# A change to a kernel

A Trainium2 kernel in raw Bass. Each change is traced through the code before it is run; then its result is given, and at the end why.

## The inputs

From the reference program:

~~~python
D_MODEL = 1024
BATCH = 1
SEQ = 256
DEPTH = 2
CTX_LEN = 256
GRID_W = 64
N_HEADS = 16
HEAD_DIM = D_MODEL // N_HEADS
D_FF = 2816
N_MIXERS = 2
NA_KH_MAX = 8
NA_KW = 16
NA_QC = 16
NA_KBW = 2 * NA_KW
CONV_W = 3
ROPE_BASE = 10000.0
N_MOD = 9
N_NA_LAYERS = (DEPTH + N_MIXERS - 1) // N_MIXERS
N_CONV_LAYERS = DEPTH // N_MIXERS
DN_ALPHA = (2.0 * DEPTH) ** 0.25
DN_BETA = (8.0 * DEPTH) ** -0.25
LN_EPS = 1e-6
N_META = 16
CHUNK = 128
PAD = CHUNK
ROPE_THETA = 10000.0
EPS = 1e-6
LB_FLOOR = 1e-30
RET_HEADS = 4
RET_DK = 128
RET_DV = 256
HG_HEADS = 8
HG_DK = 128
HG_DV = 128
DA_HEADS = 8
DA_DH = 64
DA_DV = 2 * DA_DH
N_BRANCH = 3
BRANCH_WIDTH = 1024
Q_BLOCK = 128
MASK_VALUE = -1e30
RET_QK_W = RET_HEADS * RET_DK
RET_V_W = RET_HEADS * RET_DV
HG_K_W = HG_HEADS * HG_DK
HG_V_W = HG_HEADS * HG_DV
DA_QK_W = DA_HEADS * 2 * DA_DH
DA_V_W = DA_HEADS * DA_DV
IN_WIDTH = sum(IN_SPLITS)
F32 = jnp.float32
_drawn_inputs = setup_inputs
def setup_inputs(seed=0):
    out = dict(first_inputs(seed))
    for name, value in second_inputs(seed + 1).items():
        if name != "x":
            out[name + "_2"] = value
    return out
def setup_inputs(seed=0):
    import zlib
    import numpy as np
    out = dict(_drawn_inputs(seed))
    spreads = {}
    factors = {'na_rpb': 26.951,
     'hg_lb_2': 13.119,
     'da_subln_g_2': 4.827,
     'norm_ffn_g_2': 2.842,
     'ffn_conv_b_2': 5.51,
     'norm_final_g_2': 8.114}
    for name, (base, spread) in spreads.items():
        noise = np.random.default_rng([zlib.crc32(name.encode()), seed]).standard_normal(out[name].shape)
        drawn = base * np.exp(spread * noise) if base else spread * noise
        out[name] = jnp.asarray(drawn.astype(out[name].dtype))
    for name, factor in factors.items():
        out[name] = (out[name] * factor).astype(out[name].dtype)
    return out
~~~

## The kernel

This version passes the check below. Parts that the changes do not touch are left out, as marked.

~~~python
from contextlib import ExitStack
import math
import numpy as np
import concourse.bass as bass
from concourse import mybir
F32 = mybir.dt.float32
F32R = mybir.dt.float32r
I32 = mybir.dt.int32
ALU = mybir.AluOpType
ACT = mybir.ActivationFunctionType
AX = mybir.AxisListType
P = 128
D = 1024
KT = D // P
F = 2816
FT = F // P
SEQ = 256
CTX = 256
N_META = 16
T1 = SEQ + CTX
T2 = N_META + SEQ
DEPTH = 2
PW = 512
UW = 256
NSLOT = 4
SHALLOW = ((0, 4), (4, 4))
DEEP = ((0, 4), (4, 4), (8, 4), (12, 4), (16, 3), (19, 3))
# ... lines 28 to 34 stand in the diff
HH = 8
DH = 8
ALPHA = (2.0 * DEPTH) ** 0.25
EPS = 1e-6
IN_W = 13312
TURN = 4
CHUNKS = ((0, 128), (128, 128), (256, 16))
LEVELS = (1, 2, 4, 8, 16, 32, 64)
NEG = -1e30
COLS = {}
_at = 0
for _name, _n in (("c", 2 * KT), ("ada_b", DEPTH * 9 * KT), ("ln_g", DEPTH * 3 * KT), ("ln_b", DEPTH * 3 * KT),
                  ("mix_g", DEPTH * KT), ("ffn_g", DEPTH * KT), ("final_g", KT), ("sc_w", 3 * KT),
                  ("conv_w", DEPTH * 3 * 2 * FT), ("conv_b", DEPTH * 2 * FT), ("hg_lb", DEPTH * KT),
                  ("subln", DEPTH), ("lam", DEPTH * 4)):
    COLS[_name] = _at
    _at += _n
NCOL = _at
C1 = {"ident": 0, "rot": 128, "cos": 256, "sin": 512, "colmask": 768, "fold": 832}
# ... lines 54 to 84 left out
def second_constants():
# ... lines 86 to 99 left out
    reset = np.ones(T2, np.float32)
    reset[[t0 for t0, _ in CHUNKS]] = 0.0
# ... lines 102 to 110 left out
def gemm_steps(w):
    steps = []
    def add(name, units, src, layer=0, t0=0, T=SEQ, kch=SHALLOW, unroll=False):
# ... lines 114 to 127 left out
    for layer in range(DEPTH):
# ... lines 129 to 149 left out
    for layer in range(DEPTH):
        w_in = w["w_in_2"][layer]
        for n, kinds in enumerate(((("store", 4, 0, 0), ("store", 4, 1024, 8), ("gate", 4, 2048, 16)),
# ... lines 153 to 164 left out
            add("mgate", 4, plain(w_in, 10240 + n * D), layer, T=T2)
            steps[-1]["n"] = n
            steps[-1]["begun"] = 2
            add("branch", 4, plain(w["w_branch_2"][layer, n]), layer, T=T2)
# ... lines 169 to 176 left out
    for s in steps:
        s["U0"], s["S0"] = U, S
# ... lines 179 to 181 left out
def part_hosts():
    return [S0 + x * n // parts for S0, n, parts in ADA_HOSTS for x in range(parts)]
HOST = part_hosts()
def ada_parts(S):
    return [A for A in range(ADA_PARTS) if HOST[A] == S] if isinstance(S, int) else ()
def turn_host(t):
    return HOST[4 * TURN * t - 1]
RPB_W = 128
def two_block_kernel(nc, w, tokens, meta, cols_d, const1_d, const2_d, rpb_d, rpb_skew, out_d):
    steps, n_chunks = gemm_steps(w)
    ctx = ExitStack()
    with ctx:
        def sem(name):
            return ctx.enter_context(nc.semaphore(name))
# ... lines 196 to 206 left out
        R = Region(base)
# ... lines 208 to 215 left out
        ones = R.take("ones", [P, P])
# ... lines 217 to 219 left out
        RS = R.take("RS", [P, 2, T1])
# ... lines 221 to 258 left out
        NT = Region(A4.at - 4 * (NH * 6 * GRID_W + CTX) - 4 * KT * T1)
        SB = NT.take("SB", [P, 4, T1])
        PT = NT.take("PT", [P, 4, T1])
# ... lines 262 to 268 left out
        B = Region(common_end)
        H = B.take("H", [P, KT, T2])
# ... lines 271 to 281 left out
        EX = B.take("EX", [P, KT, T2])
        MI = B.take("MI", [P, 24, T2])
        MJ = B.take("MJ", [P, 8, T2])
        MG = B.take("MG", [P, 8, T2])
        assert B.at <= arena - 4 * NC2 - 96
        QB = Region(oh_at).take("QB", [P, KT, T2])
# ... lines 288 to 299 left out
        TN = Region(b_inner).take("TN", [P, KT, T2])
        PS = ctx.enter_context(nc.psum_tensor("PS", [P, 8, PW], F32))
# ... lines 302 to 313 left out
        s_free = sem("units_evacuated")
# ... lines 315 to 331 left out
        s_rdev = sem("rdev_ready")
# ... lines 333 to 337 left out
        ACTS = {"glu": 1, "cgate": 1, "gate": 1, "forget": 2, "mgate": 1, "conv": 3}
# ... lines 339 to 351 left out
        def ahead(s, i, p):
            nch = len(s["kch"])
            for c in range(nch):
                S = s["S0"] + 2 * nch * i + nch * p + c + NSLOT
# ... lines 356 to 382 left out
        def unit_of(S):
            s = next(s for s in reversed(steps) if s["S0"] <= S)
            return s["U0"] + (S - s["S0"]) // len(s["kch"])
# ... lines 386 to 388 left out
        for A in range(ADA_PARTS):
            before = previous(A)
            due = HOST[before] + 4 if before is not None else {PSG: 47, PRS: 47, TAIL: 71}.get(part_slot[A], 1)
            issue.append(max([due] + issue[-1:]))
        assert all(at <= HOST[A] + 4 for A, at in enumerate(issue))
# ... lines 394 to 396 left out
        def col(name, n=0, w=1):
            return cols[:, bass.ds(COLS[name] + n, w)]
        def flat(ap):
            return ap.rearrange("p a t -> p (a t)")
        def bc(ap, n):
            return bass.AP(ap.tensor, ap.offset, [ap.ap[0], [0, n], *ap.ap[1:]])
        def sm(name, c=0):
            names = ("ag", "ag_", "gate", "gate_", "xg", "xb", "ab", "ab_", "lbm0", "lbm1", "olb0", "olb1",
                     "sub", "lam", "t0", "t1", "t2", "t3")
            at = names.index(name + "_" * c) * KT
            return small[:, at:at + KT]
        def smcol(name, n, c=0, w=1):
            names = ("ag", "ag_", "gate", "gate_", "xg", "xb", "ab", "ab_", "lbm0", "lbm1", "olb0", "olb1",
                     "sub", "lam", "t0", "t1", "t2", "t3")
            return small[:, bass.ds(names.index(name + "_" * c) * KT + n, w)]
        turns_done, pairs_done = [0], [0]
        SUM_BANK, VAR_BANK, COL_BANK, ROW_BANK = 4, 5, 5, 6
        def bank(p, j, n=1):
            return PS[:, 2 * p + j:2 * p + j + n, :]
        def ones_pair(b, src, T, v):
# ... lines 417 to 422 stand in the diff
            for k in range(n):
                last = nc.tensor.matmul(dst, ones[:], src[:, k, :], start=(k == 0), stop=(k == n - 1))
            return last
        def merge_room(n, u):
            if n == 0:
                return MG[:, 2 * u:2 * u + 2, :]
            if n == 2:
                return GR[:, 2 * u:2 * u + 2, :]
            return GR1[:, 2 * u:2 * u + 2, :] if u < 3 else GR2[:, :, :]
        def early_bank(n, u):
            return ((4, 6), (6, 6), (0, 2))[n][u]
        def gate_room(s, n):
            if s["name"] == "gate" and s["tile"] == 16:
                return MI[:, bass.ds(16 + n, 2), :]
            return MG[:, bass.ds(n, 2), :]
        s_nvt = sem("na_values_transposed")
        s_nvc = sem("na_values_copied")
        s_nrot = sem("na_rotated")
        s_nrc = sem("na_rope_cosine_parts")
        s_nr1 = sem("na_sin_part")
        s_nr2 = sem("na_roped")
        s_ns = sem("na_scores")
        s_nm = sem("na_biased_and_max")
        s_ne = sem("na_exp")
        s_nr = sem("na_sum_inverse")
        s_nw = sem("na_even_probs")
# ... lines 449 to 454 stand in the diff
        s_vt = sem("values_transposed")
        s_vc = sem("values_copied")
        s_rot = sem("rotated")
        s_rope1 = sem("sin_part")
        s_rope2 = sem("roped")
        s_dec = sem("decay_ready")
        s_ropec = sem("rope_cosine_parts")
        s_rs = sem("ret_scores")
        s_rd = sem("ret_scores_decayed")
        s_lamp = sem("lambda_products")
        s_lams = sem("lambda_sums")
        s_lame = sem("lambda_exps")
        s_ds = sem("da_scores")
        s_dx = sem("da_masked_and_max")
        s_de = sem("da_exp")
        s_dw = sem("da_weights")
        s_dt = sem("da_weights_transposed")
        s_dp = sem("da_values_summed")
# ... lines 473 to 499 left out
        s_rrd = sem("rms_rdev")
        s_modd_final = sem("rms_scaled_final")
        s_rmod = sem("rms_scaled")
# ... lines 503 to 505 left out
        ident = con1[:, 0:P]
# ... lines 507 to 524 left out
        def pair_rdev(n, v):
            if n == 0:
                return bc(MJ[:, v, :], 2)
# ... lines 528 to 542 left out
        def tail_high(act, layer, n, v):
            act.wait_ge(s_ot, pair_first(layer, n) + v + 1)
            nc.scalar.copy(OH[:, 2 * v:2 * v + 2, :], EX[:, 2 * v:2 * v + 2, :]).then_inc(s_oth, 1)
# ... lines 546 to 558 left out
        def values_pe(pe, s, n):
# ... lines 560 to 565 left out
            for f in range(KT):
                last = nc.tensor.transpose(PS[0:wd, 4 + f // 4, (f % 4) * P:(f % 4 + 1) * P],
                                           src[:, f, t0:t0 + wd], ident)
            last.then_inc(s_vt, 1)
        def values_act(act, s, n):
            t0, wd = CHUNKS[n]
            act.wait_ge(s_vt, 3 * (3 * s["layer"] + s["values"]) + n + 1)
            nc.scalar.copy(VT[0:wd, n, :].rearrange("p (a t) -> p a t", a=2), PS[0:wd, 4:6, :]).then_inc(s_vc, 1)
# ... lines 574 to 602 left out
        def ret_pe(pe, layer, U_end, early):
            pe.wait_ge(s_free, U_end + 2)
# ... lines 605 to 693 left out
        def lambda_pe(pe, layer):
            pe.wait_ge(s_lamp, layer + 1)
            nc.tensor.matmul(PS[:, 6, 0:2], ones[:], sm("t0")[:, 0:2], start=True, stop=True).then_inc(s_lams, 1)
# ... lines 697 to 703 left out
        def lambda_dve(dve, link, layer):
# ... lines 705 to 708 left out
            link(nc.vector.tensor_scalar(sm("sub")[:, 0:1], col("subln", layer), 1.0 - lambda_init, None, ALU.mult))
        def da_pe(pe, s, U_end, early):
            layer = s["layer"]
            pe.wait_ge(s_free, U_end + 2)
            u0, hh0 = DU * layer, tail_first(layer, 2)
            rope_pe(pe, s, (14, 15), U_end + 2)
# ... lines 715 to 765 left out
        def da_act(act, layer, early_split, early_gate):
            u0, hh0 = DU * layer, tail_first(layer, 2)
            for t in range(DU + 8):
                if 5 <= t < DU + 5:
# ... lines 770 to 781 left out
                    last = nc.scalar.copy(wt[:, 0:full * P].rearrange("p (c t) -> p c t", c=full)[:, :, 0:wd],
                                          PS[:, 4, 0:full * P].rearrange("p (c t) -> p c t", c=full)[:, :, 0:wd])
                    if n == 2:
                        last = nc.scalar.copy(wt[0:N_META, 2 * P:2 * P + wd], PS[0:N_META, 4, 2 * P:2 * P + wd])
# ... lines 786 to 796 left out
                if t >= 7 and (t - 7) % 3 == 2:
                    h = (t - 7) // 3
                    act.wait_ge(s_o, hh0 + h + 1)
                    nc.scalar.copy(EX[:, h, :], PS[:, 5 + h % 2, 0:T2])
# ... lines 801 to 810 left out
                if t >= 8 and (t - 8) % 3 == 2:
                    h = (t - 8) // 3
                    act.wait_ge(s_oms, hh0 + h + 1)
                    nc.scalar.copy(MI[:, 16 + h, :], PS[:, 7, 0:T2]).then_inc(s_osum, 1)
# ... lines 815 to 871 left out
        Q_, CBT, K_ = MI[:, 0:8, :], MI[:, 8:16, :], MI[:, 16:24, :]
# ... lines 873 to 918 left out
        def hg_pe(pe, layer, U_end, early):
            pe.wait_ge(s_free, U_end + 2)
# ... lines 921 to 935 left out
            for n in range(2):
                for h in range(HH):
                    last = nc.tensor.transpose(PS[:, 2 * n + h // 4, (h % 4) * P:(h % 4 + 1) * P],
                                               K_[:, h, n * P:(n + 1) * P], ident)
# ... lines 940 to 950 left out
            def outs(v):
                if v == 3:
                    pe.wait_ge(s_free, U_end + 4)
# ... lines 954 to 963 left out
            def square_sums(v):
                pe.wait_ge(s_osq, u0 + v + 1)
                for x in range(2):
                    last = nc.tensor.matmul(PS[:, hg_out_bank(v) + x, 0:T2], ones[:], QB[:, 2 * v + x, :],
# ... lines 968 to 994 left out
        def hg_act(act, layer, early_split, early_gate):
# ... lines 996 to 1004 left out
            for n in range(2):
                act.wait_ge(s_ht, t + LEVEL_PE + n + 1)
                nc.scalar.copy(KDT[:, n, :].rearrange("p (a t) -> p a t", a=2),
# ... lines 1008 to 1023 left out
        def hg_pool_first(pool, layer, U_end):
            pool.wait_ge(s_free, U_end + 2)
            nc.gpsimd.memset(AM[:], 0.0).then_inc(s_hp, 1)
            left_exponents(pool, layer, 0)
        def left_exponents(pool, layer, n):
# ... lines 1029 to 1034 left out
            left, _, _ = halves((EX, MJ)[n % 2][:], LEVELS[n])
            cl, _, ref = halves(CBT, LEVELS[n])
# ... lines 1037 to 1075 left out
        def right_exponents(dve, layer, n):
# ... lines 1077 to 1082 left out
            _, er, _ = halves((EX, MJ)[n % 2][:], LEVELS[n])
            _, cr, ref = halves(CBT, LEVELS[n])
            nc.vector.tensor_tensor(er, cr, ref, ALU.subtract).then_inc(s_hr, 1)
        def level_operands(dve, layer, n):
            s = LEVELS[n]
            el, er, _ = halves((EX, MJ)[n % 2][:], s)
            kl, _, _ = halves(K_, s)
            _, qr, _ = halves(Q_, s)
            bl, br, _ = halves((QB, QB1)[n % 2][:], s)
# ... lines 1092 to 1096 left out
        def hg_dve(dve, link, layer, early_split, early_gate):
            t, d, a, p = HT * layer, HDV * layer, HAC * layer, HPO * layer
            def pick_scores():
# ... lines 1100 to 1102 left out
                for c, (t0, wd) in enumerate(CHUNKS):
                    mask = con2[0:wd, m:m + wd].bitcast(I32)
                    if c < 2:
                        for g in range(2):
                            last = nc.vector.copy_predicated(AM[:, 4 * g:4 * g + 4, t0:t0 + wd], bc(mask, 4),
                                                             PS[:, 2 * c + g, :].rearrange("p (h t) -> p h t", h=4))
                    else:
                        last = nc.vector.copy_predicated(AM[0:wd, :, t0:t0 + wd], bc(mask, HH),
                                                         PS[0:wd, 4, 0:HH * wd].rearrange("p (h t) -> p h t", h=HH))
                last.then_inc(s_hk, 1)
            def pick_level(n, c):
# ... lines 1114 to 1120 left out
                for t0, wd, src in parts:
                    src = src.rearrange("p a (h t) -> p (a h) t", t=wd)
                    mask = con2[0:wd, m:m + wd].bitcast(I32)
                    last = nc.vector.copy_predicated(right_half(AM[0:wd, :, t0:t0 + wd], s),
                                                     bc(right_half(mask, s), HH), right_half(src, s))
# ... lines 1126 to 1180 left out
        NU = 4 * KT
# ... lines 1182 to 1194 left out
        def na_values_pe(pe, h):
# ... lines 1196 to 1200 left out
            for f in range(4):
                last = nc.tensor.transpose(PS[:, SUM_BANK, f * P:(f + 1) * P], NVT[:, 4 * a + f, n * P:(n + 1) * P],
                                           ident)
            last.then_inc(s_nvt, 1)
        def na_values_act(act, h):
            n, a = divmod(h, 2)
            act.wait_ge(s_nvt, h + 1)
            nc.scalar.copy(NV[:, n, a * PW:(a + 1) * PW], PS[:, SUM_BANK, :]).then_inc(s_nvc, 1)
        def na_rope_dve(dve, i):
            sin = bc(con1[:, C1["sin"]:C1["sin"] + SEQ], 2)
            x, rot = na_tiles(i), RS[:, i % 2, :].rearrange("p (a t) -> p a t", a=2)
            dve.wait_ge(s_nrot, i + 1)
            nc.vector.tensor_tensor(rot, PS[:, COL_BANK, :].rearrange("p (a t) -> p a t", a=2), sin,
                                    ALU.mult).then_inc(s_nr1, 1)
            dve.wait_ge(s_nr1, i + 1)
            dve.wait_ge(s_nrc, i + 1)
            nc.vector.tensor_tensor(x, x, rot, ALU.add).then_inc(s_nr2, 1)
        def na_bias_dve(dve, heads):
            dve.wait_ge(s_bias, 16 * 12)
            tb = TB[:, heads, :, :].rearrange("p h j c -> p (h j) c")
            colmask = con1[:, C1["colmask"]:C1["colmask"] + GRID_W]
            nc.vector.tensor_tensor(tb, tb, bc(colmask, 6 * (heads.stop - heads.start)), ALU.add)
        def na_pe(pe, U_end):
            pe.wait_ge(s_free, U_end + 2)
            pe.wait_ge(s_mod, ADA // TURN)
# ... lines 1226 to 1231 stand in the diff
                    if j >= 2:
                        pe.wait_ge(s_nm, 2 * j - 2)
                    for hl in range(2):
# ... lines 1235 to 1244 stand in the diff
                        for hl in range(2):
                            last = nc.tensor.matmul(PS[64 * hl:64 * hl + 64, 6 + hp % 2, qt * P:(qt + 1) * P],
                                                    NV[:, c, (2 * hp + hl) * HD:(2 * hp + hl + 1) * HD],
# ... lines 1248 to 1262 stand in the diff
            return SB[:, u % 6, :] if u % 6 < 4 else SB2[:, u % 6 - 4, :]
        def na_act(act):
            act.wait_ge(s_lb, 1)
            e = small[:, 15 * KT:17 * KT]
            nc.scalar.activation(e, e, ACT.Exp).then_inc(s_lbe, 1)
# ... lines 1268 to 1277 stand in the diff
                    nc.scalar.activation(sb(u), sb(u), ACT.Exp, bias=nst[:, u % 6, 0:1], scale=-1.0,
                                         accum_out=nst[:, u % 6, 1:2]).then_inc(s_ne, 1)
                if t >= 11 and (t - 11) % 4 == 3:
                    hp = (t - 11) // 4
                    act.wait_ge(s_no, 2 * hp + 2)
                    nc.scalar.copy(XH[:, hp, 0:SEQ], PS[:, 6 + hp % 2, 0:SEQ]).then_inc(s_no_high, 1)
        def na_dve(dve, link):
            a0, a1 = col("hg_lb", 0, KT), col("hg_lb", KT, KT)
            link(nc.vector.tensor_tensor(sm("t0"), a0, a1, ALU.max))
            link(nc.vector.tensor_tensor(sm("t1"), a0, sm("t0"), ALU.subtract))
            nc.vector.tensor_tensor(sm("t2"), a1, sm("t0"), ALU.subtract).then_inc(s_lb, 1)
            nc.vector.memset(TBZ[:, NH * 6 * GRID_W:], 0.0)
            na_rope_dve(dve, 7)
            for t in range(NU + 12):
                if 2 <= t < NU + 2:
                    u = t - 2
                    dve.wait_ge(s_ne, u + 1)
                    nc.vector.reciprocal(nst[:, u % 6, 2:3], nst[:, u % 6, 1:2]).then_inc(s_nr, 1)
                    if u % 2:
                        dve.wait_ge(s_nr, u + 1)
                        nc.vector.tensor_scalar(sb(u), sb(u), nst[:, u % 6, 2:3], None, ALU.mult).then_inc(s_nwd, 1)
                if t < NU:
                    hd, qt = 2 * (t // 4) + t % 2, t // 2 % 2
                    dve.wait_ge(s_ns, t + 1)
                    if t >= 6:
                        dve.wait_ge(s_nt, t - 5)
                    at = (6 * hd + 2 - 2 * qt) * GRID_W
                    b = TBZ[:, at:at + SEQ]
                    b = bass.AP(b.tensor, b.offset, [b.ap[0], [NH * 6 * GRID_W - at, 2], [1, SEQ]])
                    bk = score_bank(t)
# ... lines 1308 to 1314 stand in the diff
        def na_low(dve, hp):
            dve.wait_ge(s_no_high, hp + 1)
            nc.vector.tensor_tensor(XL[:, hp, 0:SEQ], PS[:, 6 + hp % 2, 0:SEQ], XH[:, hp, 0:SEQ].bitcast(F32),
                                    ALU.subtract).then_inc(s_no_low, 1)
        def na_pool(pool):
            cos = bc(con1[:, C1["cos"]:C1["cos"] + SEQ], 2)
            for i in range(KT):
                pool.wait_ge(s_nrot, i + 1)
                nc.gpsimd.tensor_tensor(na_tiles(i), na_tiles(i), cos, ALU.mult).then_inc(s_nrc, 1)
            for u in range(0, NU, 2):
                pool.wait_ge(s_nr, u + 1)
                nc.gpsimd.tensor_scalar(sb(u), sb(u), nst[:, u % 6, 2:3], None,
                                        ALU.mult).then_inc(s_nw, 1)
        def rms_squares(m):
            return SQ if m and m % 2 == 0 else TN
        def rms_pe_pair(pe, m, v):
            if m and v == 3:
                pe.wait_ge(s_sqacc, 5 * m)
                nc.tensor.matmul(PS[:, VAR_BANK, 0:T2], ones[:], rms_squares(m)[:, 0, :], start=True, stop=False)
            pe.wait_ge(s_rsq, 4 * m + v + 1)
            last = ones_pair(VAR_BANK, rms_squares(m), T2, v)
            if v == 3:
                last.then_inc(s_rsum, 1)
        def rms_act_pair(act, m, v, U_end):
            k = slice(2 * v, 2 * v + 2)
            if m:
                act.wait_ge(s_free, U_end + v - 1)
            nc.scalar.activation(rms_squares(m)[:, k, :], H[:, k, :], ACT.Square).then_inc(s_rsq, 1)
        def rms_act(act, m):
            act.wait_ge(s_rsum, m + 1)
            nc.scalar.activation(RS[:, 0, 0:T2], PS[:, VAR_BANK, 0:T2], ACT.Ln, bias=epsc[:, 0:1],
                                 scale=1.0 / D).then_inc(s_rln, 1)
            act.wait_ge(s_rln, m + 1)
            nc.scalar.activation(RS[:, 1, 0:T2], RS[:, 0, 0:T2], ACT.Exp, scale=-0.5).then_inc(s_rrd, 1)
            if m < 4:
                for k in range(0, KT, 2):
                    act.wait_ge(s_rmod, KT * m + k + 2)
# ... lines 1352 to 1363 stand in the diff
                                            ALU.subtract).then_inc(s_rxl, 1)
        block = ctx.enter_context(nc.Block())
        @block.sync
        def _(sp):
            def ada_src(n, c):
                layer, i = divmod(n, ADA // DEPTH)
                v = w["ada_w"][layer].rearrange("(k p) n -> p k n", p=P)
                return [v[:, 2 * c + x, PW * i:PW * i + PW] for x in range(2)]
            def load(dst, loaded, parts):
                for src, ks, ns in parts:
                    sp.dma_start(dst[:, ks, ns], src).then_inc(loaded, 16)
            def load_ada(dst, loaded, n, c):
                for x, src in enumerate(ada_src(n, c)):
                    d = dst[:, 2 * x:2 * x + 2, :].rearrange("p a n -> p (a n)")
                    sp.dma_start(d, src).then_inc(loaded, 16)
            def load_part(A):
                slot, before = part_slot[A], previous(A)
                if before is not None:
                    sp.wait_ge(s_ada, 4 * ADA_FIRST + before + 1)
                elif slot == PSG:
                    sp.wait_ge(s_hl, FT + 2)
                elif slot == TAIL:
                    sp.wait_ge(s_chunk, steps[2]["S0"] + 4)
# ... lines 1387 to 1389 left out
            def load_unit(s, u, p, S0):
                for c, (k0, nk) in enumerate(s["kch"]):
                    S, slot = S0 + c, slot_of(s, p, c)
# ... lines 1393 to 1400 left out
            for s in steps:
                nch = len(s["kch"])
                if rolled(s):
                    with sp.Fori(0, s["units"] // 2) as i:
                        for p in range(2):
                            load_unit(s, 2 * i + p, p, s["S0"] + nch * (2 * i + p))
                else:
                    for u in range(s["units"]):
                        load_unit(s, u, u % 2, s["S0"] + nch * u)
            sp.wait_ge(s_modd_final, KT)
            sp.dma_start(out_d, TN[:, :, N_META:T2]).then_inc(s_out, 16)
            sp.wait_ge(s_out, 16)
        @block.tensor
        def _(pe):
            for _ in range(4):
                pe.sem_inc(s_chunk, 1)
            norms = rmss = 0
# ... lines 1418 to 1455 left out
            def early_chunk(s, x):
                u, c = divmod(x, 2)
                S, b = s["S0"] + x, early_bank(s["n"], u)
# ... lines 1459 to 1469 left out
            for n_step, s in enumerate(steps):
# ... lines 1471 to 1477 left out
                elif name in ("store", "gate", "forget", "mgate", "conv"):
                    mh, ml = NHh, NHl
                elif name == "branch":
# ... lines 1481 to 1483 left out
                def rows_ready(u, c, k_end):
                    if not rolled(s) and u:
                        return
                    if name in ("glu", "v", "cgate"):
                        pe.wait_ge(s_xl, 2 * norms + c + 1)
                    if name == "branch":
                        pe.wait_ge(s_tail_low, pair_first(s["layer"], s["n"]) + 2 * c + 2)
                    if s.get("after_rms"):
                        pe.wait_ge(s_rxl, 2 * rmss + c - 1)
# ... lines 1493 to 1498 left out
                def gemm_unit(u, p, S, slot0):
                    kch = s["kch"]
                    for c, (k0, nk) in enumerate(kch):
# ... lines 1502 to 1506 left out
                        for j in range(2):
                            out = bank(p, j)[:, :, 0:T].rearrange("p a n -> p (a n)")
# ... lines 1509 to 1523 left out
                def sum_pair(v):
                    pe.wait_ge(s_acc, 5 * (norms + 1))
                    nc.tensor.matmul(PS[:, SUM_BANK, 0:T], ones[:], row_acc(T), start=True, stop=False)
                    pe.wait_ge(s_free, s["U0"] + v + 3)
                    return ones_pair(SUM_BANK, X, T, v)
                U_end, nch = s["U0"] + s["units"], len(s["kch"])
                if rolled(s):
                    with pe.Fori(0, s["units"] // 2) as i:
                        for p in range(2):
                            gemm_unit(2 * i + p, p, s["S0"] + nch * (2 * i + p), slot_of(s, p, 0))
                else:
                    if s.get("norm") and norms == 0:
                        pe.wait_ge(s_ones, 1)
                    for u in range(s.get("begun", 0), s["units"]):
                        gemm_unit(u, u % 2, s["S0"] + nch * u, slot_of(s, u % 2, 0))
                        if s["U0"] + u - 1 in turn_unit:
                            ada_columns(turn_unit.index(s["U0"] + u - 1))
                        if s.get("at") == 9216 and u == 1:
                            lambda_pe(pe, s["layer"])
                        if s.get("at") == 7168 and u == 0:
                            pe.wait_ge(s_lame, s["layer"] + 1)
                        if s.get("values") is not None and u < 3:
                            values_pe(pe, s, u)
                        if u in s.get("rope", ()):
# ... lines 1548 to 1553 stand in the diff
                        pe.wait_ge(s_sq, 4 * norms + v + 1)
# ... lines 1555 to 1567 stand in the diff
                    (ret_pe, hg_pe, da_pe)[s["mixer"]](pe, s if s["mixer"] == 2 else s["layer"], U_end,
                                                       lambda x: early_chunk(steps[n_step + 1], x))
        @block.scalar
        def _(act):
            norms = rmss = 0
            def split_high(S, slot, nk):
                act.wait_ge(s_raw[slot], 8 * (S - slot) + 32)
                act.wait_ge(s_chunk, S + 1)
                nc.scalar.copy(high[:, slot, 0:nk, :], raw[:, slot, 0:nk, :]).then_inc(s_high, 1)
            def split_x_high(m):
                for k in range(0, KT, 2):
                    act.wait_ge(s_modd, KT * m + k + 2)
                    T = T1 if m < 2 else SEQ
                    nc.scalar.copy(XH[:, k:k + 2, 0:T], TQ[:, k:k + 2, 0:T]).then_inc(s_xh, 1)
            def residual_rows(m, T):
                for k in range(KT):
                    dst = X[:, k, 0:T] if m < 5 else H[:, k, N_META:T2]
                    nc.scalar.activation(dst, TC[:, k, 0:T], ACT.Identity, bias=sm("xb")[:, k:k + 1],
# ... lines 1586 to 1595 left out
            def early_high(x, s):
                split_high(s["S0"] + NSLOT + x, x, 4)
            def early_sigmoid(u, s):
                b = early_bank(s["n"], u)
                act.wait_ge(s_chunk, s["S0"] + 2 * u + 6)
                nc.scalar.activation(merge_room(s["n"], u), PS[:, b:b + 2, 0:T2], ACT.Sigmoid).then_inc(s_act, 1)
            for n_step, s in enumerate(steps):
                name, T = s["name"], s["T"]
                def epilogue(u, p):
                    U = s["U0"] + u
                    done = s["S0"] + len(s["kch"]) * (u + 1) + 4
                    if name == "glu":
                        act.wait_ge(s_hl, s["hid0"] + u + 1)
                        act.wait_ge(s_chunk, done)
                        nc.scalar.activation(SG[:, p:p + 1, 0:T], bank(p, 0)[:, :, 0:T],
                                             ACT.Sigmoid).then_inc(s_act, 1)
                    elif name == "cgate":
                        act.wait_ge(s_chunk, done)
                        act.wait_ge(s_free, U + 1)
                        nc.scalar.copy(SG[:, p:p + 1, 0:T], bank(p, 0)[:, :, 0:T]).then_inc(s_act, 1)
                    elif name in ("gate", "mgate"):
                        act.wait_ge(s_chunk, done)
                        room = merge_room(s["n"], u) if name == "mgate" else gate_room(s, 2 * u)
                        nc.scalar.activation(room, bank(p, 0, 2)[:, :, 0:T],
                                             ACT.Sigmoid).then_inc(s_act, 1)
                    elif name == "forget":
                        act.wait_ge(s_chunk, done)
                        ps = bank(p, 0, 2)[:, :, 0:T]
# ... lines 1624 to 1626 left out
                    elif name == "conv":
# ... lines 1628 to 1630 left out
                        for j in range(2):
                            ft = FT * j + u
                            nc.scalar.activation(CB[:, 2 * p + j:2 * p + j + 1, :], bank(p, j)[:, :, 0:T], ACT.Identity,
                                                 bias=col("conv_b", s["layer"] * 2 * FT + ft),
                                                 scale=col("conv_w", (3 * s["layer"] + 2) * 2 * FT + ft)
                                                 ).then_inc(s_act, 1)
                def conv_high(u, p):
                    act.wait_ge(s_gb, s["gb0"] + u + 1)
                    nc.scalar.copy(G2H[:, bass.ds(u, 1), :], SG2[:, 2 + p:3 + p, :]).then_inc(s_hh, 1)
                def second(u, p):
                    U = s["U0"] + u
                    if name == "glu":
                        act.wait_ge(s_free, U + 3)
                        nc.scalar.copy(GH[:, bass.ds(u, 1), 0:T], SG[:, p:p + 1, 0:T]).then_inc(s_hh, 1)
                    elif name == "bgate":
                        act.wait_ge(s_free, U + 3)
                        nc.scalar.copy(GH[:, bass.ds(2 * u, 2), 0:T],
# ... lines 1648 to 1652 left out
                    elif name == "add":
                        rms_act_pair(act, rmss, u, s["U0"] + 4)
# ... lines 1655 to 1678 left out
                    level_exps(act, s["layer"], 0)
                if s.get("norm"):
                    m = norms
# ... lines 1682 to 1686 left out
                    nc.scalar.activation(RS[:, 0, 0:T], PS[:, VAR_BANK, 0:T], ACT.Ln, bias=epsc[:, 0:1],
                                         scale=1.0 / D).then_inc(s_ln, 1)
                    act.wait_ge(s_ln, m + 1)
                    nc.scalar.activation(RS[:, 1, 0:T], RS[:, 0, 0:T], ACT.Exp, scale=-0.5).then_inc(s_rdev, 1)
# ... lines 1691 to 1698 left out
                    norms += 1
                    if norms == 6:
# ... lines 1701 to 1705 left out
                        rmss = 1
                if s.get("rms"):
                    rms_act(act, rmss)
                    rmss += 1
# ... lines 1710 to 1715 left out
                if name == "branch" and s["n"] == 2:
                    for hf in range(2):
                        k = slice(4 * hf, 4 * hf + 4)
                        act.wait_ge(s_yadd, 8 * s["layer"] + 2 * hf + 6)
                        nc.scalar.copy(NHh[:, k, :], Y[:, k, :]).then_inc(s_yh, 1)
        @block.vector
        def _(dve):
# ... lines 1723 to 1727 left out
            norms = rmss = 0
            for _ in range(4):
                dve.sem_inc(s_low, 1)
            for _ in range(2):
# ... lines 1732 to 1740 left out
            def columns(m):
                layer, r = divmod(m, 3)
                ng = (layer * 3 + r - 1) if m else None
                for c in range(2 if m < 2 else 1):
                    shift, scale, _ = vectors(m, c)
                    link(nc.vector.tensor_scalar(sm("ag", c), scale, 1.0, None, ALU.add))
                    if m:
                        link(nc.vector.tensor_tensor(sm("ab", c), sm("ag", c), col("ln_b", ng * KT, KT), ALU.mult))
                        link(nc.vector.tensor_tensor(sm("ab", c), sm("ab", c), shift, ALU.add))
                        link(nc.vector.tensor_tensor(sm("ag", c), sm("ag", c), col("ln_g", ng * KT, KT), ALU.mult))
# ... lines 1751 to 1756 left out
            def modulate(m, src, T, before=None):
                def rows(hf):
                    if before:
                        before(hf)
                    for k in range(4 * hf, 4 * hf + 4):
# ... lines 1762 to 1766 left out
                def x_low(hf):
                    k = slice(4 * hf, 4 * hf + 4)
                    dve.wait_ge(s_xh, 4 * m + 2 * hf + 2)
# ... lines 1770 to 1789 left out
            def ada_modulation(t):
# ... lines 1791 to 1793 left out
                bias = col("ada_b", 4 * TURN * t, 4 * TURN).rearrange("p (x j) -> p x j", j=4)
# ... lines 1795 to 1799 left out
            nc.vector.memset(ones[:], 1.0).then_inc(s_ones, 1)
# ... lines 1801 to 1817 left out
            def early_low(x, s):
                split_low(s["S0"] + NSLOT + x, x, 4)
# ... lines 1820 to 1823 left out
            for n_step, s in enumerate(steps):
# ... lines 1825 to 1827 left out
                def epilogue(u, p):
                    U = s["U0"] + u
                    done = s["S0"] + len(s["kch"]) * (u + 1) + 4
                    if name == "glu":
                        glu_hidden(u, p)
                    elif name == "res":
                        dve.wait_ge(s_chunk, done)
                        if u == 0:
                            dve.wait_ge(s_res, KT * (norms + 1))
                        for j in range(2):
                            for c in range(T // SEQ):
                                t = slice(c * SEQ, (c + 1) * SEQ)
                                x = X[:, bass.ds(2 * u + j, 1), t]
                                last = nc.vector.scalar_tensor_tensor(x, bank(p, j)[:, :, t],
# ... lines 1842 to 1844 left out
                    elif name in ("q", "k", "v"):
                        dve.wait_ge(s_chunk, done)
                        ps = bank(p, 0, 2)[:, :, 0:T]
# ... lines 1848 to 1852 left out
                    elif name == "cgate":
                        f = bass.ds(u, 1)
                        dve.wait_ge(s_act, s["act0"] + u + 1)
                        nc.vector.tensor_tensor(UP[:, f, 1:SEQ + 1], SG[:, p:p + 1, 0:T],
                                                bank(p, 1)[:, :, 0:T], ALU.mult).then_inc(s_free, 1)
                        dve.wait_ge(s_free, U + 3)
                        for tap in range(3):
                            w_tap = col("sc_w", tap * KT + u)
# ... lines 1861 to 1868 left out
                    elif name == "bgate":
                        dve.wait_ge(s_chunk, done)
                        dve.wait_ge(s_hl, s["hid0"] + u + 1)
                        nc.vector.tensor_tensor(SG[:, p, :].rearrange("p (a t) -> p a t", a=2),
                                                CV[:, bass.ds(2 * u, 2), :],
                                                bank(p, 0, 2)[:, :, 0:T], ALU.mult).then_inc(s_free, 1)
                    elif name == "store":
                        dve.wait_ge(s_chunk, done)
                        dst = MJ[:, bass.ds(2 * u, 2), :] if s["tile"] == 24 else MI[:, bass.ds(s["tile"] + 2 * u, 2), :]
                        nc.vector.tensor_copy(dst, bank(p, 0, 2)[:, :, 0:T]).then_inc(s_free, 1)
                    elif name == "gate":
                        dve.wait_ge(s_act, s["act0"] + u + 1)
                        d = gate_room(s, 2 * u)
                        nc.vector.tensor_tensor(d, d, bank(p, 0, 2)[:, :, 0:T], ALU.mult).then_inc(s_free, 1)
                    elif name in ("forget", "mgate"):
# ... lines 1884 to 1889 left out
                    elif name == "branch":
                        dve.wait_ge(s_chunk, done)
                        f = slice(2 * u, 2 * u + 2)
                        ps = bank(p, 0, 2)[:, :, 0:T]
# ... lines 1894 to 1899 left out
                    elif name == "add":
                        dve.wait_ge(s_chunk, done)
                        f = bass.ds(2 * u, 2)
                        nc.vector.tensor_tensor(H[:, f, :], H[:, f, :], bank(p, 0, 2)[:, :, 0:T],
                                                ALU.add).then_inc(s_free, 1)
                    elif name == "conv":
                        for j in range(2):
                            ft = FT * j + u
                            ps = bank(p, j)
                            dve.wait_ge(s_act, s["act0"] + 3 * u + j + 1)
                            for tap in (1, 0):
                                sh = 2 - tap
                                c = CB[:, 2 * p + j:2 * p + j + 1, sh:T2]
                                ins = nc.vector.scalar_tensor_tensor(
                                    c, ps[:, :, 0:T2 - sh], col("conv_w", (3 * s["layer"] + tap) * 2 * FT + ft), c,
# ... lines 1915 to 1921 left out
                    if name == "conv":
                        dve.wait_ge(s_act, s["act0"] + 3 * u + 3)
                        nc.vector.tensor_tensor(SG2[:, p:p + 1, :], SG2[:, p:p + 1, :], CB[:, 2 * p:2 * p + 1, :],
                                                ALU.mult).then_inc(s_mid, 1)
                        dve.wait_ge(s_mid, s["mid0"] + 4 * u + 4)
                        dve.wait_ge(s_hl, s["hid0"] + u + 1)
                        nc.vector.tensor_tensor(SG2[:, 2 + p:3 + p, :], SG2[:, p:p + 1, :],
                                                CB[:, 2 * p + 1:2 * p + 2, :], ALU.mult).then_inc(s_gb, 1)
                def glu_hidden(u, p):
                    sg = SG[:, p:p + 1, 0:T]
                    dve.wait_ge(s_act, s["act0"] + u + 1)
                    nc.vector.tensor_tensor(sg, sg, bank(p, 0)[:, :, 0:T], ALU.mult).then_inc(s_mid, 1)
                    dve.wait_ge(s_mid, s["mid0"] + u + 1)
                    nc.vector.tensor_tensor(sg, sg, bank(p, 1)[:, :, 0:T], ALU.mult).then_inc(s_free, 1)
                between = None
                if name == "gate" and s["tile"] == 32:
                    def between():
                        hg_cumulate(dve, link, s["layer"])
                        right_exponents(dve, s["layer"], 0)
# ... lines 1941 to 1947 stand in the diff
                    if s.get("at") == 9216 and u == 3:
                        lambda_dve(dve, link, s["layer"])
                    if u in s.get("rope", ()):
                        rope_dve(dve, s, s["rope"][u])
                    if name == "k" and u == 3:
                        na_bias_dve(dve, slice(0, 12))
                    if name == "q" and u == 0:
                        na_bias_dve(dve, slice(12, NH))
                behind(dve, s, split_low, epilogue, second, between, None if rolled(s) else after)
                if s is steps[0]:
                    dve.wait_ge(s_mod, 2)
                    gates(0)
                if name == "gate" and s["tile"] == 32:
                    level_operands(dve, s["layer"], 0)
                if s.get("norm"):
                    m = norms
                    dve.wait_ge(s_sum, m + 1)
                    for q in range(4):
                        k = slice(2 * q, 2 * q + 2)
                        nc.vector.scalar_tensor_tensor(TC[:, k, 0:T], bc(PS[:, SUM_BANK, 0:T], 2), -1.0 / D,
# ... lines 1968 to 1973 left out
                    link(nc.vector.tensor_scalar(sm("xg"), col("ln_g", m * KT, KT), al, None, ALU.mult))
                    link(nc.vector.tensor_scalar(sm("xb"), col("ln_b", m * KT, KT), al, None, ALU.mult))
                    dve.wait_ge(s_cen, 4 * (m + 1))
                    dve.wait_ge(s_rdev, m + 1)
                    def standardise(hf):
                        k = slice(4 * hf, 4 * hf + 4)
                        return nc.vector.tensor_tensor(TC[:, k, 0:T], TC[:, k, 0:T], bc(RS[:, 1, 0:T], 4), ALU.mult)
                    if m < 5:
                        modulate(m + 1, TC, T, lambda hf: link(standardise(hf)))
# ... lines 1983 to 1985 left out
                    norms += 1
                    if norms == 6:
                        rms_dve(dve, 0, "mix_g", 0)
                        rmss = 1
                if s.get("rms"):
                    rms_dve(dve, rmss, *s["rms"])
                    rmss += 1
# ... lines 1993 to 1998 left out
                if name == "branch" and s["n"] == 2:
                    for hf in range(2):
                        k = slice(4 * hf, 4 * hf + 4)
                        dve.wait_ge(s_yh, 2 * s["layer"] + hf + 1)
# ... lines 2003 to 2005 left out
        def _(pool):
# ... lines 2007 to 2048 left out
            norms = rmss = 0
            for s in steps:
                U_end = s["U0"] + s["units"]
                if s.get("norm"):
                    add_rows(s, norms)
                    norms += 1
                if s.get("rms"):
                    rmss += 1
                    add_squares(rmss)
# ... lines 2058 to 2065 left out
                if s["name"] == "res" and s["layer"] == 0 and s["r"] == 0:
                    pool.wait_ge(s_free, U_end + 2)
                    pool.wait_ge(s_xl, 4)
                    pool.wait_ge(s_skew_out, 16)
                    for j in range(6):
                        pool.wait_ge(s_free, U_end + 3 + j)
# ... lines 2072 to 2077 left out
                if s["name"] == "res" and s["layer"] == 1 and s["r"] == 2:
                    pool.wait_ge(s_free, U_end + 2)
                    pool.dma_start(H[:, :, 0:N_META], meta).then_inc(s_meta, 16)
# ... lines 2081 to 2085 left out
                if s["name"] == "forget":
                    hg_pool_first(pool, s["layer"], U_end)
# ... lines 2088 to 2121 left out
~~~

## The check

Each version is built for the chip and then run in the instruction-level simulator with its race detector on. The run must end, and the outputs must be finite and agree with the reference within bounds. A version can fail by a data race, a semaphore race, a deadlock, NaN or inf, wrong values, a read of memory that it has not written, or a refusal by the build. The simulator fills memory that was never written with NaN and refuses most reads of bytes that still belong to an earlier tile.

## Change 1, to the kernel above

~~~diff
--- before.py
+++ after.py
@@ -28,7 +28,7 @@
 ADA = DEPTH * 9 * D // PW
 ADA_FIRST = 4
 ADA_PARTS = 4 * (ADA - ADA_FIRST)
-ADA_HOSTS = ((0, 32, 80), (44, 24, 24), (68, 16, 16), (84, 4, 8))
+ADA_HOSTS = ((0, 32, 80), (44, 24, 24), (68, 16, 24))
 NH, HD = 16, 64
 GRID_W, GRID_H = 64, SEQ // 64
 RH = 4
@@ -417,6 +417,10 @@
             for k in (2 * v, 2 * v + 1):
                 last = nc.tensor.matmul(PS[:, b, 0:T], ones[:], src[:, k, 0:T], start=(k == 0), stop=(k == KT - 1))
             return last
+        def keep_busy(pe, n, bank=2):
+            for _ in range(n):
+                nc.tensor.matmul(PS[:, bank, 0:2 * P].rearrange("p (a t) -> p a t", a=2), ones[:], bc(ident, 2),
+                                 start=True, stop=True)
         def row_acc(T):
             return ACC[:, T1 - T:T1]
         def ones_sum(dst, src, n):
@@ -449,6 +453,7 @@
         s_nwd = sem("na_odd_probs")
         s_nt = sem("na_probs_transposed")
         s_nc = sem("na_probs_copied")
+        s_ncd = sem("na_probs_copied_by_dve")
         s_no = sem("na_heads_out")
         s_no_high = sem("na_out_high")
         s_no_low = sem("na_out_low")
@@ -1226,6 +1231,10 @@
             na_rope_pe(pe, 7)
             pe.wait_ge(s_nr2, KT)
             pe.wait_ge(s_nvc, KT)
+            def copied(u):
+                pe.wait_ge(s_nc, u + 1 - (u + 3) // 4)
+                if u:
+                    pe.wait_ge(s_ncd, (u + 3) // 4)
             for j in range(NU // 2 + 4):
                 if j < NU // 2:
                     hp, qt = j // 2, j % 2
@@ -1235,10 +1244,19 @@
                         r = slice(64 * hl, 64 * hl + 64)
                         nc.tensor.matmul(PS[:, score_bank(2 * j + hl), :], NQ[r, hp, qt * P:(qt + 1) * P],
                                          NK[r, hp, :], start=True, stop=True).then_inc(s_ns, 1)
+                if 3 <= j < NU // 2 + 3:
+                    for u in (2 * j - 6, 2 * j - 5):
+                        pe.wait_ge(s_nwd if u % 2 else s_nw, u // 2 + 1)
+                        if u >= 2:
+                            copied(u - 2)
+                        for c in range(4):
+                            last = nc.tensor.transpose(PS[:, 2 + u % 2, c * P:(c + 1) * P],
+                                                       sb(u)[:, c * P:(c + 1) * P], ident)
+                        last.then_inc(s_nt, 1)
                 if j >= 4:
                     v = j - 4
                     hp, qt = v // 2, v % 2
-                    pe.wait_ge(s_nc, 2 * v + 2)
+                    copied(2 * v + 1)
                     if qt == 0 and hp >= 2:
                         pe.wait_ge(s_no_low, hp - 1)
                     for c in range(4):
@@ -1248,15 +1266,6 @@
                                                     PT[:, (2 * v + hl) % 4, c * P:(c + 1) * P],
                                                     start=(c == 0), stop=(c == 3))
                     last.then_inc(s_no, 1)
-                if 3 <= j < NU // 2 + 3:
-                    for u in (2 * j - 6, 2 * j - 5):
-                        pe.wait_ge(s_nwd if u % 2 else s_nw, u // 2 + 1)
-                        if u >= 2:
-                            pe.wait_ge(s_nc, u - 1)
-                        for c in range(4):
-                            last = nc.tensor.transpose(PS[:, 2 + u % 2, c * P:(c + 1) * P],
-                                                       sb(u)[:, c * P:(c + 1) * P], ident)
-                        last.then_inc(s_nt, 1)
         def score_bank(t):
             return (0, 1, 4, 5)[t % 4]
         def sb(u):
@@ -1268,10 +1277,11 @@
             for t in range(NU + 12):
                 if 7 <= t < NU + 7:
                     u = t - 7
-                    act.wait_ge(s_nt, u + 1)
-                    if u >= 4:
-                        act.wait_ge(s_no, u // 2 - 1)
-                    nc.scalar.copy(PT[:, u % 4, :], PS[:, 2 + u % 2, :]).then_inc(s_nc, 1)
+                    if u % 4 != 1:
+                        act.wait_ge(s_nt, u + 1)
+                        if u >= 4:
+                            act.wait_ge(s_no, u // 2 - 1)
+                        nc.scalar.copy(PT[:, u % 4, :], PS[:, 2 + u % 2, :]).then_inc(s_nc, 1)
                 if 1 <= t <= NU:
                     u = t - 1
                     act.wait_ge(s_nm, u + 1)
@@ -1308,7 +1318,13 @@
                     nc.vector.tensor_tensor_reduce(sb(t).rearrange("p (a n) -> p a n", a=2),
                                                    PS[:, bk, :].rearrange("p (a n) -> p a n", a=2), b, -1.0, -NEG,
                                                    ALU.add, ALU.min, nst[:, t % 6, 0:1]).then_inc(s_nm, 1)
-                if t == NU + 4:
+                if 7 <= t < NU + 7 and (t - 7) % 4 == 1:
+                    u = t - 7
+                    dve.wait_ge(s_nt, u + 1)
+                    if u >= 4:
+                        dve.wait_ge(s_no, u // 2 - 1)
+                    nc.vector.tensor_copy(PT[:, u % 4, :], PS[:, 2 + u % 2, :]).then_inc(s_ncd, 1)
+                if t == NU + 8:
                     hg_bounds(dve, link)
                 if t >= 11 and (t - 11) % 4 == 3:
                     na_low(dve, (t - 11) // 4)
@@ -1352,12 +1368,12 @@
                     nc.scalar.copy(NHh[:, k:k + 2, :], TN[:, k:k + 2, :]).then_inc(s_rxh, 1)
         def rms_dve(dve, m, name, layer):
             dve.wait_ge(s_rrd, m + 1)
-            for k in range(KT):
-                out = s_rmod if m < 4 else s_modd_final
-                nc.vector.scalar_tensor_tensor(TN[:, k, :], H[:, k, :], col(name, layer * KT + k), RS[:, 1, 0:T2],
-                                               ALU.mult, ALU.mult).then_inc(out, 1)
-            if m < 4:
-                for hf in range(2):
+            for hf in range(2):
+                for k in range(4 * hf, 4 * hf + 4):
+                    out = s_rmod if m < 4 else s_modd_final
+                    nc.vector.scalar_tensor_tensor(TN[:, k, :], H[:, k, :], col(name, layer * KT + k),
+                                                   RS[:, 1, 0:T2], ALU.mult, ALU.mult).then_inc(out, 1)
+                if m < 4:
                     k = slice(4 * hf, 4 * hf + 4)
                     dve.wait_ge(s_rxh, 4 * m + 2 * hf + 2)
                     nc.vector.tensor_tensor(NHl[:, k, :], TN[:, k, :], NHh[:, k, :].bitcast(F32),
@@ -1548,6 +1564,7 @@
                             rope_pe(pe, s, s["rope"][u], s["U0"] + u + 2)
                 if s.get("norm"):
                     sum_pair(3).then_inc(s_sum, 1)
+                    keep_busy(pe, 3)
                     if norms == 0:
                         pe.wait_ge(s_mod, sum(U is None or U + 1 < U_end for U in turn_unit))
                     for v in range(4):
@@ -1555,13 +1572,29 @@
                         last = ones_pair(VAR_BANK, TQ, T, v)
                     last.then_inc(s_var, 1)
                     norms += 1
+                    keep_busy(pe, 4)
+                    pe.wait_ge(s_rdev, norms)
+                    keep_busy(pe, 6)
                     if norms == 6:
                         for v in range(4):
                             rms_pe_pair(pe, rmss, v)
                         rmss += 1
+                        keep_busy(pe, 5)
+                        pe.wait_ge(s_rrd, rmss)
+                        keep_busy(pe, 5)
                 if s.get("rms"):
+                    pe.wait_ge(s_free, U_end + 2)
+                    keep_busy(pe, 2)
                     rms_pe_pair(pe, rmss, 3)
                     rmss += 1
+                    if rmss < 5:
+                        keep_busy(pe, 5)
+                        pe.wait_ge(s_rrd, rmss)
+                        keep_busy(pe, 5)
+                if name == "mgate" and s["n"] == 2:
+                    keep_busy(pe, 7, 6)
+                if name == "branch" and s["n"] == 2:
+                    keep_busy(pe, 7, 6)
                 if name == "q":
                     na_pe(pe, U_end)
                 if "mixer" in s:
@@ -1941,7 +1974,7 @@
                 def after(u):
                     if u in s.get("pairs", ()):
                         na_rope_dve(dve, s["pairs"][u])
-                    if s["S0"] <= HOST[-1]:
+                    if s["S0"] <= HOST[-1] + 8:
                         ada_turns(s["U0"] + u)
                     if s.get("at") == 9216 and u == 0:
                         lambda_products(s["layer"])
~~~

### Trace

1. Diff, in order.
 - `ADA_HOSTS` loses its fourth entry, and the third takes 24 parts.
 - `keep_busy` writes 256 columns of bank 2 (or 6) from `ones` and `ident`.
 - New semaphore `s_ncd`; `copied(u)` in `na_pe`; the transposes move ahead of the value matmuls.
 - ACT skips probability copies with `u % 4 == 1`, and DVE makes them into `PT`; `hg_bounds` moves to `t == NU + 8`.
 - `rms_dve` interleaves its low halves.
 - PE gains `keep_busy` calls plus waits on `s_rdev`, `s_rrd` and `s_free`.
 - The `after` bound becomes `HOST[-1] + 8`.

2. Host table. ADA = 2·9·1024/512 = 36, so ADA_PARTS = 4·32 = 128. Old parts: 80+24+16+8 = 128. New parts: 80+24+24 = 128. Parts 0..103 keep their hosts. The third entry gives 68 + x·16//24: x=0 and 1 give 68, x=7 gives 72, x=23 gives 83. It carries at most two parts per chunk, against 80/32 = 2.5 on average in the first entry.

3. Does the issue assertion still hold? `HOST` stays nondecreasing, and `due` is `HOST[before] + 4` or a constant. The TAIL constant 71 is within 68 + 4 for any part from 104 on. The slot assignment is in left-out lines. For parts already hosted below 68 nothing changed, and the later ones all have a bound of at least 72. The assertion closes on the printed terms.

4. Turns. `turn_host(t)` is HOST[16t-1]. Turn 6 is HOST[95] = 44+15 = 59, unchanged. Turn 7 is HOST[111] = 72 (was 75), and turn 8 is HOST[127] = 83 (was 87). With 22 glu units of two chunks, then four res units of six, the following steps start at 68, 76 and 84. Chunk 83 is the last unit before the step at 84, so `ada_columns(8)` runs at that step's u=0, because PE tests `s["U0"] + u - 1`. Does DVE reach it? `s["S0"] <= HOST[-1]` would give 84 <= 83, false; the new bound is 91, so the hook runs there. `na_pe` waits `s_mod` for 36//4 = 9 afterwards, and the DVE hook comes before `na_dve`. No cycle appears.

5. Do the shifted turns collide with rotations in COL_BANK = 5? The bodies of `ada_columns` and `na_rope_pe` are left out, so their waits cannot be checked. On DVE `na_rope_dve` precedes `ada_turns`. This remains a risk without a printed fault.

6. Counts in `copied`. DVE owns u = 1, 5, .., 29. (u+3)//4 gives 0 at u=0, 1 at u=1 and u=4, 2 at u=5, 8 at u=31. ACT's count u+1-(u+3)//4 gives 1, 1, 4, 4, 24. ACT copies 0, 2, 3, 4 by u=4, which is 4. At u=31 the totals are 24 and 8, matching the producers. Each semaphore has one incrementing engine, in order.

7. PT slots. DVE writes only slot 1. For u=5 it waits `s_no >= 1`, so v=0, which read slots 0 and 1, is done. For u=29 it waits 13, so v=12, which read u=24 and 25, is done. ACT keeps the same guard for the other slots. Bank 3 holds u=1, then u=3: the transposes of u=3 call `copied(1)`, which waits `s_ncd >= 1`. Bank 3 then goes to u=5 after `copied(3)`, which waits `s_nc >= 3` (0, 2, 3). Both readers are covered.

8. Does the reorder or the new DVE wait deadlock? First: DVE at t=8 needs `s_nt >= 2`, from PE j=3. That iteration's scores need `s_nm >= 4`, and its odd transpose needs `s_nwd >= 1`, from DVE t=3. Middle: DVE t=12, u=5, needs `s_nt >= 6` from j=5. Its scores need `s_nm >= 8` (DVE t=7), `s_nwd >= 3` comes at t=7, and `copied(3)` needs ACT t=10, whose earlier exps need `s_nm <= 9` (DVE t=8). It also needs `s_no >= 1` from j=4, where `copied(1)` rests on DVE t=8. Last: DVE t=36, u=29, needs j=17, with `s_nwd` from t=31. Value v=15 at j=19 needs ACT's copy of u=31 at t=38, which needs `s_no >= 14`, from v=13 at j=17. All dependencies point backwards. `na_low` for hp=7 is at t=42, below 44.

9. `hg_bounds` at t=40 is inside the loop of 44. All eight DVE copies have issued by t=36, and the last exp statistics are used by t=33. It closes.

10. `rms_dve`. For hf=0, DVE issues k=0..3 and then waits `s_rxh >= 4m+2`. ACT needs `s_rmod` of 8m+2 and 8m+4, both given. For hf=1 it waits 4m+4 after 8m+8. DVE writes columns 4..7 of TN only after the wait for 4m+2, so ACT has by then read columns 0..3. At m=4 all eight increments still go to `s_modd_final`.

11. `keep_busy` in bank 2 after `sum_pair(3)`. That call waits `s_free >= U0+6`; with two initial increments this is the evacuation of unit 3, the last of four. Bank 2 therefore has no reader, and norm work reads banks 4 and 5. In the rms branch the explicit `s_free >= U_end+2` gives the same cover. The next GEMM writes on the same engine, and the Trainium skill states that matmuls start and complete in program order. `start=True` clears the bank's flags, but no group is open there; the next odd unit opens its own.

12. New PE waits. `s_rdev >= norms` follows the PE's own `s_var` increment, and ACT gives m+1. `s_rrd >= rmss` follows `s_rsum`; after norm 6 it waits 1, then 2, 3, 4 for later steps, and the final step skips it. None needs a later PE instruction.

13. Bank 6 calls at `mgate` and `branch` with n=2. Early banks for n=2 are 0 and 2, and units use banks 0..3. Bank 6 last held head 7 (5 + 7%2), copied to `EX` by ACT. ACT's sigmoids of the first mgate units, which PE waits for through `s_free`, follow the attention work. The exact square wait is left out, but the sum of head 7's squares in bank 7 needs its output first. After `branch`, the printed readers of bank 6 read it only once PE has written it again.

14. Operands. `bc(ident, 2)` is [128, 2, 128] with a zero step, and the output has the same shape within one 2 KiB bank. Both inputs are in SBUF, as TensorE needs. Is `ident` loaded before the first call, in the first norm? The `ada_columns` calls come earlier and the wait lies in left-out lines; no printed line shows it missing.

15. Weighing. The riskiest new access is DVE's copy of bank 3 into PT slot 1 beside ACT; `copied(u - 2)` and `s_no >= u // 2 - 1` close it. What remains is bank 5 under the shifted turns and the constant load before `ident` is read. The forecast is that the version passes.

Verdict before the run: it passes the check (chance of passing: 79 in 100).

### Result

The version passed the check. It also gave the right result on a Trainium2 chip.

## Why change 1 passed

A near version deadlocked:

~~~text
DeadlockException: Deadlock detected!
simulate(): machine quiescent with 22 timeline(s) still parked — deadlock:
  core 0 I-19241: parked on SemWait { wait: SyncWait { sync_type: semaphore, id: 124, ant_name: Some("chunks_multiplied"), wait_mode: sem_ge_imm, wait_value: Some(92), wait_reg: None }, receive_overhead_ns: 8 }
  core 0 I-22797: parked on SemWait { wait: SyncWait { sync_type: semaphore, id: 124, ant_name: Some("chunks_multiplied"), wait_mode: sem_ge_imm, wait_value: Some(92), wait_reg: None }, receive_overhead_ns: 7 }
[cut]
~~~

From that version to this one:

~~~diff
--- before.py
+++ after.py
@@ -1975,5 +1975,5 @@
                     if u in s.get("pairs", ()):
                         na_rope_dve(dve, s["pairs"][u])
-                    if s["S0"] <= HOST[-1]:
+                    if s["S0"] <= HOST[-1] + 8:
                         ada_turns(s["U0"] + u)
                     if s.get("at") == 9216 and u == 0:
~~~

The easiest place to break was the shortened host table. In the new `ADA_HOSTS` the last part sits at 68 + 23·16//24 = 83; before, it sat at 84 + 7·4//8 = 87. The `q` step starts at chunk 84. Turn 8 is hosted at 83, and PE looks one unit back with `if s["U0"] + u - 1 in turn_unit`, so its `ada_columns` call falls in the first unit of the `q` step. DVE must therefore still call `ada_turns` in that step. The old test, `s["S0"] <= HOST[-1]`, would read 84 <= 83 and skip it; with `HOST[-1] + 8` it reads 84 <= 91 and keeps it.

The near version differs only in that bound and deadlocked with two instructions parked on `chunks_multiplied` >= 92. That value is `done` for unit 1 of the step at 84: 84 + 2·2 + 4. So PE stopped before finishing that unit, likely on something only the skipped DVE turn supplies; the printed message does not show PE's own wait. The rule comes from the code: every turn for which PE forms columns must also be taken by DVE.

The other new access, DVE's share of the probability copies, is counted correctly by `copied` and guarded by `s_no`.

The trace in hindsight. The forecast was right. Step 4 decided it: it computed 84 <= 83 as false and 84 <= 91 as true, and the near version's deadlock confirms that this bound is needed. Step 4 tied the turn to the later wait of 9 on `s_mod`; the near run stopped earlier, before unit 1 of the `q` step was multiplied.



Steps 3, 4, 5, 13 and 14 leaned on left-out lines: slot assignment, `turn_unit`, the bodies of `ada_columns` and `na_rope_pe`, the square wait, and the load of `ident`. The pass settles for the simulator the doubts on bank 5 and on `ident`; the correct result on the chip supports this separately, without proving every ordering there.

To carry over. When a change moves the last entry of a schedule table to an earlier chunk, recompute every guard that reads that entry, and check that an engine which acts one unit later still has its partner's call in the step it falls into.
